# A change to a kernel

A Trainium2 kernel in raw Bass. Each change is traced through the code before it is run; then its result is given, and at the end why.

## The inputs

From the reference program:

~~~python
D_MODEL = 1024
BATCH = 1
SEQ = 256
DEPTH = 2
CONV_DIM = D_MODEL // 2
CONV_WIDTH = 31
POOL_WINDOWS = (2, 4, 8, 16)
N_POOL_GROUPS = len(POOL_WINDOWS)
POOL_DIM = D_MODEL // 2
POOL_GROUP_DIM = POOL_DIM // N_POOL_GROUPS
POOL_GROUP_OUT = D_MODEL // N_POOL_GROUPS
IN_SPLITS = (CONV_DIM, 2 * CONV_DIM, 2 * CONV_DIM + POOL_DIM, 2 * CONV_DIM + POOL_DIM + D_MODEL)
IN_COLS = 2 * CONV_DIM + POOL_DIM + 2 * D_MODEL
D_FF = 2816
N_EXPERTS = 8
TOP_K = 2
D_FF_EXPERT = 3584
RMS_EPS = 1e-6
LN_EPS = 1e-5
kernel_name = "hybrid_conv_pool_gated_moe_trunk"
_drawn_inputs = setup_inputs
def setup_inputs(seed: int = 0) -> dict:
    key = jax.random.key(seed)
    ks = iter(jax.random.split(key, 32))
    n_dense = (DEPTH + 1) // 2
    n_moe = DEPTH // 2
    f32 = jnp.float32
    def nrm(shape, scale):
        return jax.random.normal(next(ks), shape, f32) * scale
    def gain(shape):
        return 1.0 + 0.02 * jax.random.normal(next(ks), shape, f32)
    return {
        "x": nrm((BATCH, SEQ, D_MODEL), 1.0),
        "mix_norm": gain((DEPTH, D_MODEL)),
        "w_in": nrm((DEPTH, D_MODEL, IN_COLS), D_MODEL ** -0.5),
        "conv_dw": nrm((DEPTH, CONV_WIDTH, CONV_DIM), CONV_WIDTH ** -0.5),
        "conv_dw_b": nrm((DEPTH, CONV_DIM), 0.02),
        "conv_ln_g": gain((DEPTH, CONV_DIM)),
        "conv_ln_b": nrm((DEPTH, CONV_DIM), 0.02),
        "w_conv_out": nrm((DEPTH, CONV_DIM, D_MODEL), CONV_DIM ** -0.5),
        "w_pool": nrm((DEPTH, N_POOL_GROUPS, POOL_GROUP_DIM, POOL_GROUP_OUT), POOL_GROUP_DIM ** -0.5),
        "pool_scale": gain((DEPTH, D_MODEL)),
        "w_out": nrm((DEPTH, D_MODEL, D_MODEL), D_MODEL ** -0.5),
        "ffn_norm": gain((DEPTH, D_MODEL)),
        "dense_w_gate": nrm((n_dense, D_MODEL, D_FF), D_MODEL ** -0.5),
        "dense_w_up": nrm((n_dense, D_MODEL, D_FF), D_MODEL ** -0.5),
        "dense_w_down": nrm((n_dense, D_FF, D_MODEL), D_FF ** -0.5),
        "router_w": nrm((n_moe, D_MODEL, N_EXPERTS), D_MODEL ** -0.5),
        "moe_w_gate": nrm((n_moe, N_EXPERTS, D_MODEL, D_FF_EXPERT), D_MODEL ** -0.5),
        "moe_w_up": nrm((n_moe, N_EXPERTS, D_MODEL, D_FF_EXPERT), D_MODEL ** -0.5),
        "moe_w_down": nrm((n_moe, N_EXPERTS, D_FF_EXPERT, D_MODEL), D_FF_EXPERT ** -0.5),
        "final_norm": gain((D_MODEL,)),
    }
def setup_inputs(seed=0):
    import zlib
    import numpy as np
    out = dict(_drawn_inputs(seed))
    spreads = {}
    factors = {}
    for name, (base, spread) in spreads.items():
        noise = np.random.default_rng([zlib.crc32(name.encode()), seed]).standard_normal(out[name].shape)
        drawn = base * np.exp(spread * noise) if base else spread * noise
        out[name] = __import__('jax').numpy.asarray(drawn.astype(out[name].dtype))
    for name, factor in factors.items():
        out[name] = (out[name] * factor).astype(out[name].dtype)
    return out
~~~

## The kernel

This version passes the check below. Parts that the changes do not touch are left out, as marked.

~~~python
from contextlib import ExitStack
import numpy as np
import concourse.bass as bass
from concourse import mybir
ALU = mybir.AluOpType
ACT = mybir.ActivationFunctionType
AX_X = mybir.AxisListType.X
F32 = mybir.dt.float32
F32R = mybir.dt.float32r
I32 = mybir.dt.int32
P = 128
UNIT = 2048
# ... lines 13 to 27 left out
def trunk_kernel(nc, x, mix_norm, w_in, conv_dw, conv_dw_b, conv_ln_g, conv_ln_b, w_conv_out, w_pool, pool_scale,
                 w_out, ffn_norm, dense_w_gate, dense_w_up, dense_w_down, router_w, moe_w_gate, moe_w_up,
                 moe_w_down, final_norm, out):
    _, S, D = x.shape
    L = w_in.shape[0]
    TAPS, CD = conv_dw.shape[1:]
    GROUPS, GD, GO = w_pool.shape[1:]
# ... lines 35 to 37 left out
    KD = D // P
# ... lines 39 to 44 left out
    SHARED = 15
# ... lines 46 to 66 left out
    assert (TB, KD, CC, GROUPS, FC, DC, FD - DC * N) == (2, 8, 4, 4, 7, 5, 256) and L == 2
# ... lines 68 to 99 left out
    U0 = len(STREAM)
# ... lines 101 to 112 left out
    PER_ITEM = dict(hi_ready=UI, lo_ready=UI, unit_used=UI, silu_ready=FC, act_ready=FC,
                    actT_landed=FC, actT_hi=FC, actT_ready=FC, onehot_ready=1, index_done=1, index_ready=1,
                    current_ready=1, y_scaled=2, gate_passed=2, item_step=3, scattered=16, rows_landed=16,
                    tokT_landed=2, tokT_hi_ready=KD, tokT_ready=KD)
    PLACES = RAW + 3
    OFTEN = {p: turn for turn, first in ((0, 0), (4, 4)) for p in (first, first + 9, first + 17, first + 25, first + 34)}
# ... lines 119 to 162 left out
    with ExitStack() as ctx:
# ... lines 164 to 167 left out
        vecs = sb("vecs", [P, 56])
        small = sb("small", [P, 16])
# ... lines 170 to 176 left out
        hT_hi = sb("hT_hi", [P, KD, S], F32R)
        hT_lo = sb("hT_lo", [P, KD, S], F32R)
# ... lines 179 to 200 left out
        rw = sb("rw", [P, KD, E])
# ... lines 202 to 209 left out
        before = carve(P)
# ... lines 211 to 224 left out
        pair = carve(8, TB)
        token = sb("token", [P, TB, 4], F32R)
        found = sb("found", [P, 4])
        next_rows, current_row = sb("next_rows", [P, 2], I32), sb("current_row", [P, 1], I32)
# ... lines 229 to 234 left out
        SLOT_ROW, MINUS_SLOT_ROW, NEXT_SHARE, SHARE = (small[:, i:i + 1] for i in range(8, 12))
# ... lines 236 to 239 left out
        rw_parts = spreadT[:, 0, :].rearrange("p (k e) -> p k e", k=KD)
# ... lines 241 to 247 left out
        tokT_hi = dT_hi[:, :].rearrange("p (k t) -> p k t", k=KD)
        tokT_lo = dT_lo[:, :].rearrange("p (k t) -> p k t", k=KD)
# ... lines 250 to 253 left out
        bank = [ctx.enter_context(nc.psum_tensor(f"bank{i}", [P, N], F32)) for i in range(8)]
# ... lines 255 to 264 left out
        gate_passed, item_step = sem("gate_passed"), sem("item_step")
# ... lines 266 to 286 left out
        xn_ready, xn_stored, x_stored = sem("xn_ready"), sem("xn_stored"), sem("x_stored")
        onehot_ready, index_done, index_ready = sem("onehot_ready"), sem("index_done"), sem("index_ready")
        found_ready, current_ready, y_scaled = sem("found_ready"), sem("current_ready"), sem("y_scaled")
        scattered, rows_landed, sums_landed = sem("scattered"), sem("rows_landed"), sem("sums_landed")
        tokT_landed, tokT_hi_ready, tokT_ready = sem("tokT_landed"), sem("tokT_hi_ready"), sem("tokT_ready")
# ... lines 292 to 317 left out
        FIRST_TURNED = (6, 7, 2, 3)
        assert R_LOW == (0, 1) and R_HIGH == (4, 5) and set(R_X) == {2, 3, 6, 7}
        def paired_blocks(banks):
            return lambda k: bank[banks[k // 2]][:, (k % 2) * S:(k % 2 + 1) * S]
# ... lines 322 to 325 left out
        V_MIX, V_FFN, V_CB, V_LG, V_LB = 0, 16, 32, 40, 48
# ... lines 327 to 403 left out
        def _(pool):
# ... lines 405 to 413 left out
            pool.memset(small[:, 4:6], -0.5)
            pool.memset(small[:, 13:14], LN_EPS)
            pool.memset(uT[:, :, 0:PAD], 0.0)
            step(pool.memset(mean_w[:, :], 1.0 / CD))
            pool.memset(small[:, 12:13], 0.0).then_inc(consts_ready, 1)
            def inverse_root():
                pool.wait_ge(meansq_ready, seen.next(meansq_ready))
                pool.tensor_tensor(small[:, 6:8], small[:, 2:4], small[:, 4:6], ALU.pow).then_inc(rstd_ready, 1)
            for g, w in enumerate(WINDOWS):
# ... lines 423 to 426 left out
                for band, cols in ((band_0, P + REACH), (band_1, P)):
# ... lines 428 to 431 left out
                    step(pool.tensor_tensor(band[:, g, 0:P], band[:, g, 0:P], ident[:, :], ALU.subtract))
            pool.memset(small[:, 12:13], 0.0).then_inc(consts_ready, 1)
            inverse_root()
            def router_constants():
# ... lines 436 to 448 left out
                step(pool.tensor_scalar(SLOT_ROW, row_no[:, 0:1], float(S), None, ALU.add))
                pool.tensor_scalar(MINUS_SLOT_ROW, SLOT_ROW, -1.0, None, ALU.mult)
                pool.memset(small[:, 14:15], 0.0)
                pool.memset(slot_of[:, :], NOWHERE)
                step(pool.memset(comb_of[:, :], 0.0))
                pool.memset(small[:, 12:13], 0.0).then_inc(consts_ready, 1)
            for l in range(L):
                for c, first, n, before_this in ADDS:
# ... lines 457 to 459 left out
                    part = conv[:, c, :] if first is None else tap_prod[:, (len(PRODUCTS) * l + first) % PRODS, :]
                    pool.tensor_tensor(conv[:, c, :], part, tap_prod[:, (len(PRODUCTS) * l + n) % PRODS, :],
                                       ALU.add).then_inc(prod_added, 1)
                pool.wait_ge(gain_landed, seen.next(gain_landed, 16))
                pool.wait_ge(gates_ready, seen.next(gates_ready, 2 * TB))
                for h in range(2):
                    for b in range(TB):
                        pool.wait_ge(gates_ready, seen.next(gates_ready))
                        part = gate_p[:, b, h * N:(h + 1) * N]
                        pool.tensor_tensor(part, part, row_gain[:, h * N:(h + 1) * N], ALU.mult).then_inc(gate_p_scaled, 1)
# ... lines 470 to 474 left out
            for b in range(TB):
                pool.tensor_scalar(xn[b], xs[:, b, :], small[:, 6 + b:7 + b], None, ALU.mult).then_inc(xn_ready, 1)
            def gate_opened():
                pool.tensor_tensor(small[:, 15:16], small[:, 14:15], small[:, 14:15], ALU.add).then_inc(gate_passed, 1)
# ... lines 479 to 481 left out
            def item(i):
# ... lines 483 to 485 left out
                pool.indirect_dma_start(sums, bass.IndirectOffsetOnAxis(ap=current_row[:, 0:1], axis=0), y_rows, None,
                                        bounds_check=S + P - 1, compute_op=ALU.add).then_inc(scattered, 16)
# ... lines 488 to 498 left out
        def _(act):
            seen = Seen(PER_ITEM)
            unit = [0]
            def split_to(n):
                while unit[0] < n:
                    u = unit[0]
                    slot, landed, _ = where(u, seen.item is not None)
                    act.wait_ge(raw_landed[slot], seen.at(raw_landed[slot], landed))
                    old = released_by(u, seen.item is not None)
                    if old is not None:
                        act.wait_ge(unit_used, seen.at(unit_used, old + 1))
                    elif u >= SPLIT:
                        act.wait_ge(unit_used, U0 + 2)
                    width = unit_width(u)
                    act.activation(w_hi[split_place(u, seen.item is not None)][:, 0:width], place[slot][:, 0:width], ACT.Copy).then_inc(hi_ready, 1)
                    unit[0] += 1
            def rstd(b):
                return small[:, 6 + b:7 + b]
            def sum_of_squares(b):
                act.activation(junk, xs[:, b, :], ACT.Square, accum_out=small[:, b:b + 1]).then_inc(sumsq_ready, 1)
                act.wait_ge(sumsq_ready, seen.next(sumsq_ready))
            def operand_block(k, dst, gain, block_of):
                scale = 1.0 if gain is None else vecs[:, gain + k:gain + k + 1]
                act.activation(dst(k), block_of(k), ACT.Copy, scale=scale).then_inc(hT_hi_ready, 1)
            def operand(h, dst, gain, banks):
                for k in range(4 * h, 4 * h + 4):
                    if k % 2 == 0:
                        act.wait_ge(xT_done, seen.next(xT_done))
                    operand_block(k, dst, gain, paired_blocks(banks))
            hT_of = lambda k: hT_hi[:, k, :]
            prods = [0]
            def tap_products(l, n):
                while prods[0] < len(PRODUCTS) * l + n:
                    c, j = PRODUCTS[prods[0] - len(PRODUCTS) * l]
                    if prods[0] >= PRODS:
                        old_l, old = divmod(prods[0] - PRODS, len(PRODUCTS))
                        act.wait_ge(prod_added, len(ADDS) * old_l + PRODUCT_USED[old])
                    tap = taps[:, l, CC * j + c:CC * j + c + 1]
                    bias = vecs[:, V_CB + CC * l + c:V_CB + CC * l + c + 1] if j == 0 else 0.0
                    act.activation(tap_prod[:, prods[0] % PRODS, :], uT[:, c, j:j + S], ACT.Identity, scale=tap,
                                   bias=bias).then_inc(prod_ready, 1)
                    prods[0] += 1
            def gate_half(done, s, banks):
                dst, c = (gate_c, gate_p)[s // 2], (s % 2) * N
# ... lines 543 to 549 stand in the diff
                act.wait_ge(x_ready, seen.next(x_ready, 2 * TB))
                sum_of_squares(0)
# ... lines 552 to 557 stand in the diff
                act.wait_ge(vecT_done, 1)
                act.activation(vecs[:, 0:EARLY_ROWS], bank[MIX0.low[0]][:, 0:EARLY_ROWS], ACT.Copy).then_inc(vecs_ready, 1)
                act.wait_ge(vecs_ready, 1)
                for k in range(KD):
                    act.wait_ge(first_xT_done, k + 1)
                    operand_block(k, hT_of, V_MIX, spread_blocks)
                    part = slice((k % PIECES) * N, (k % PIECES + 1) * N)
                    act.wait_ge(piece_landed[k], 16)
                    act.activation(w_hi[k // PIECES][:, part], place[k // PIECES][:, part], ACT.Copy).then_inc(hi_ready, 1)
                unit[0] = FIRST
                act.wait_ge(consts_ready, 1)
                sum_of_squares(0)
                split_to(3)
                sum_of_squares(1)
                for i in range(L):
                    act.wait_ge(tapsT_done, i + 1)
                    if i == 0:
                        act.activation(vecs[:, EARLY_ROWS:], bank[MIX0.high[0]][:, P:P + LATE_ROWS], ACT.Copy).then_inc(taps_ready, 1)
                    act.activation(taps[:, i, :], bank[MIX0.high[i]][:, 0:TAPS * CC], ACT.Copy).then_inc(taps_ready, 1)
                split_to(4)
# ... lines 578 to 584 stand in the diff
                    act.wait_ge(unit_used, seen.at(unit_used, U + 2 + 2 * i))
                    for b in range(TB):
                        act.activation(tokA[:, b, i * S:(i + 1) * S], bank[banks[b]][:, S:2 * S], ACT.Sigmoid,
                                       scale=rstd(b)).then_inc(sig_ready, 1)
                def u_columns(i):
                    act.wait_ge(uT_done, seen.next(uT_done))
                    act.activation(uT[:, 2 * i:2 * i + 2, PAD:], bank[M.u[i]][:, :].rearrange("p (c t) -> p c t", c=2),
                                   ACT.Copy).then_inc(uT_ready, 1)
                    act.wait_ge(uT_ready, seen.next(uT_ready))
                act.wait_ge(rstd_ready, seen.next(rstd_ready))
                sigmoid_of_b(0, M.low)
                split_to(U + 5)
                u_columns(0)
                tap_products(l, 7)
                if l == 0:
                    act.dma_start(row_gain[:, :], pool_scale[0:1, :].to_broadcast([P, D])).then_inc(gain_landed, 16)
                    act.dma_start(rw[:, :, :], router_w[0].rearrange("(k p) e -> p k e", p=P)).then_inc(rw_landed, 16)
# ... lines 602 to 638 left out
                act.activation(ln_std[:, :], bank[M.var][:, 0:S], ACT.Sqrt, bias=small[:, 13:14]).then_inc(std_ready, 1)
                for c in range(CC):
                    if c % 2 == 0:
                        act.wait_ge(normed, seen.next(normed))
                    g, b = (vecs[:, v:v + 1] for v in (V_LG + CC * l + c, V_LB + CC * l + c))
                    act.activation(conv[:, c, :], conv[:, c, :], ACT.Silu, bias=b, scale=g).then_inc(silu_conv, 1)
# ... lines 645 to 654 left out
            def silu_of_gate(c, g, width):
                act.wait_ge(unit_used, seen.at(unit_used, g + 2))
                for b in range(TB):
                    if c:
                        act.wait_ge(act_ready, seen.at(act_ready, TB * (c - 1) + b + 1))
                    act.activation(tokA[:, b, 0:width], bank[DENSE.low[b]][:, 0:width], ACT.Silu, scale=rstd(b)).then_inc(silu_ready, 1)
# ... lines 661 to 667 left out
            for v, per in ((ffn_norm, KD), (conv_dw_b, CC), (conv_ln_g, CC), (conv_ln_b, CC)):
# ... lines 669 to 675 left out
            normed_input(U, V_FFN, DENSE.x)
# ... lines 677 to 689 left out
            operand(0, hT_of, V_FFN + KD, R_X)
# ... lines 691 to 693 left out
            operand(1, hT_of, V_FFN + KD, R_X)
# ... lines 695 to 704 left out
            def first_hi():
                for k in range(KD):
                    if k % 2 == 0:
                        act.wait_ge(tokT_landed, k // 2 + 1)
                    g = V_FFN + KD + k
                    act.activation(tokT_hi[:, k, :], bank[FIRST_TURNED[k // 2]][:, (k % 2) * P:(k % 2 + 1) * P], ACT.Copy,
                                   scale=vecs[:, g:g + 1]).then_inc(tokT_hi_ready, 1)
            def gathered_hi():
                for k in range(KD):
                    if k % 4 == 0:
                        act.wait_ge(tokT_landed, seen.next(tokT_landed))
                    g = V_FFN + KD + k
                    act.activation(tokT_hi[:, k, :], bank[6 + k // 4][:, (k % 4) * P:(k % 4 + 1) * P], ACT.Copy,
                                   scale=vecs[:, g:g + 1]).then_inc(tokT_hi_ready, 1)
            def rows_of_item():
                act.wait_ge(unit_used, seen.at(unit_used, U0))
                act.wait_ge(current_ready, seen.next(current_ready))
                if seen.item is not None:
                    act.wait_ge(scattered, seen.at(scattered, 0))
                for h in range(2):
                    rows = xs[:, 0, h * N:(h + 1) * N] if seen.item is None else bank[4 + h][:, :]
                    act.activation(y_rows[:, h * N:(h + 1) * N], rows, ACT.Copy, scale=SHARE).then_inc(y_scaled, 1)
            def item_hidden_hi(slot=0):
                act.wait_ge(actT_landed, seen.next(actT_landed))
                act.activation(act_hi[:, slot, :, :], bank[2][:, :].rearrange("p (f t) -> p f t", f=4), ACT.Copy).then_inc(actT_hi, 1)
# ... lines 730 to 735 stand in the diff
            first_hi()
            seen.next(tokT_landed, 2)
            act.wait_ge(xn_stored, 16 * TB)
            used_before = TB * (DC + 1)
            def item(i):
                if seen.item is not None:
                    split_to(U0 + 1)
                    gathered_hi()
                first = seen.item is None
                if not first:
                    split_to(U0 + 3)
                    rows_of_item()
                for c in range(FC):
                    g = U0 + max(0, 6 * c - 2)
# ... lines 750 to 756 stand in the diff
                        act.wait_ge(unit_used, seen.at(unit_used, g + 2))
                    act.wait_ge(act_ready, seen.at(act_ready, used_before + c))
                    act.activation(tokA[:, 0, :], bank[0][:, :], ACT.Silu).then_inc(silu_ready, 1)
                    if first and c == 0:
                        rows_of_item()
                split_to(U0 + UI)
                item_hidden_hi(1)
            run_items(act, seen, unit, item)
            act.wait_ge(unit_used, seen.at(unit_used, U0))
            for h in range(2):
                act.activation(y_hi[:, h * N:(h + 1) * N], bank[4 + h][:, :], ACT.Copy).then_inc(y_hi_ready, 1)
            seen.item = None
            act.wait_ge(spreadT_landed, 1)
            act.activation(spreadT[:, :, :], bank[3][:, 0:TB * P].rearrange("p (b t) -> p b t", b=TB), ACT.Copy).then_inc(spreadT_ready, 1)
            for b in range(TB):
                for h in range(2):
                    act.wait_ge(scatter_added, 2 * b + h + 1)
                    act.activation((junk, tok_rows)[b][:, h * N:(h + 1) * N], xs[:, b, h * N:(h + 1) * N], ACT.Square,
                                   accum_out=small[:, 8 * h + b:8 * h + b + 1]).then_inc(sumsq_ready, 1)
# ... lines 776 to 782 left out
        def _(dve):
# ... lines 784 to 790 left out
            def split_to(n):
                while unit[0] < n:
                    u = unit[0]
                    dve.wait_ge(hi_ready, seen.at(hi_ready, pieces(u + 1)))
                    width = unit_width(u)
                    slot, _, _ = where(u, seen.item is not None)
                    split = split_place(u, seen.item is not None)
                    dve.tensor_tensor(w_lo[split][:, 0:width], place[slot][:, 0:width],
                                      w_hi[split][:, 0:width].bitcast(F32), ALU.subtract).then_inc(lo_ready, 1)
                    unit[0] += 1
            def rstd(b):
                return small[:, 6 + b:7 + b]
            def mean_squares():
                dve.wait_ge(sumsq_ready, seen.next(sumsq_ready, TB))
                dve.tensor_scalar(small[:, 2:4], small[:, 0:2], 1.0 / D, RMS_EPS, ALU.mult, ALU.add).then_inc(meansq_ready, 1)
            def operand_block(k, hi, lo, gain, block_of):
                scale = 1.0 if gain is None else vecs[:, gain + k:gain + k + 1]
                dve.scalar_tensor_tensor(lo(k), block_of(k), scale, hi(k).bitcast(F32), ALU.mult, ALU.subtract).then_inc(hT_ready, 1)
            def operand(h, hi, lo, gain, banks):
                for k in range(4 * h, 4 * h + 4):
                    if k % 2 == 0:
                        dve.wait_ge(hT_hi_ready, seen.next(hT_hi_ready, 2))
                    operand_block(k, hi, lo, gain, paired_blocks(banks))
# ... lines 814 to 820 left out
            def conv_tap(l, c, j, M):
# ... lines 822 to 825 left out
                first = j == SHARED if c == 3 else j < 2
                if not first:
                    dve.wait_ge(conv_step, last_step[c, part])
                if j == 0:
                    bias = vecs[:, V_CB + CC * l + c:V_CB + CC * l + c + 1]
                    ins = dve.tensor_scalar(sum_, src, tap, bias, ALU.mult, ALU.add)
                elif first:
                    ins = dve.tensor_scalar(sum_, src, tap, None, ALU.mult)
                else:
                    dst = conv[:, c, :] if j == TAPS - 1 and c != 3 else sum_
                    ins = dve.scalar_tensor_tensor(dst, src, tap, sum_, ALU.mult, ALU.add)
                conv_step_of(ins, (c, part))
            def join_sums(l, c, M):
                dve.wait_ge(conv_step, last_step[c, 0])
                if c == 3:
                    dve.wait_ge(prod_added, len(ADDS) * l + last_add[c])
                    rest = bank[M.u[1]][:, S:2 * S]
                else:
                    rest = bank[M.acc[c // 2]][:, S:2 * S]
                conv_step_of(dve.tensor_tensor(conv[:, c, :], rest, conv[:, c, :], ALU.add), (c, 0))
            def add_to_x(h, banks, finished):
                finished()
                for b in range(TB):
                    part = xs[:, b, h * N:(h + 1) * N]
                    dve.tensor_tensor(part, bank[banks[h][b]][:, :], part, ALU.add).then_inc(x_ready, 1)
            def all_of(unit):
                return lambda: dve.wait_ge(unit_used, seen.at(unit_used, unit))
# ... lines 853 to 868 stand in the diff
                    dve.wait_ge(hT_hi_ready, seen.next(hT_hi_ready))
                    operand_block(k, hT_of, hT_rest, V_MIX, spread_blocks)
                    part = slice((k % PIECES) * N, (k % PIECES + 1) * N)
                    dve.wait_ge(hi_ready, k + 1)
                    dve.tensor_tensor(w_lo[k // PIECES][:, part], place[k // PIECES][:, part],
                                      w_hi[k // PIECES][:, part].bitcast(F32), ALU.subtract).then_inc(lo_ready, 1)
# ... lines 875 to 881 stand in the diff
                else:
                    first_input()
                dve.wait_ge(rstd_ready, seen.next(rstd_ready))
                def u_rows(i, banks):
                    dve.wait_ge(unit_used, seen.at(unit_used, U + 2 + 2 * i))
                    for b in range(TB):
                        dve.wait_ge(sig_ready, seen.next(sig_ready))
                        part = tokA[:, b, i * S:(i + 1) * S]
                        dve.scalar_tensor_tensor(part, bank[banks[b]][:, 0:S], rstd(b), part, ALU.mult, ALU.mult).then_inc(u_ready, 1)
                done = [0]
                def conv_taps(n):
                    while done[0] < n:
                        c, j = DVE_TAPS[done[0]]
                        conv_tap(l, c, j, M)
                        if j == TAPS - 1 and c != 3:
                            join_sums(l, c, M)
                        done[0] += 1
# ... lines 899 to 921 left out
                for i in range(2):
                    part = conv[:, 2 * i:2 * i + 2, :]
                    dve.tensor_tensor(part, part, bank[M.mean][:, 0:S].unsqueeze(1).to_broadcast([P, 2, S]),
                                      ALU.subtract).then_inc(centred, 1)
                split_to(U + 16)
                for i in range(2):
                    dve.wait_ge(dT_hi_ready, seen.next(dT_hi_ready))
                    part = slice(2 * i * S, 2 * (i + 1) * S)
                    dve.tensor_tensor(dT_lo[:, part], bank[M.pooled[i]][:, :], dT_hi[:, part].bitcast(F32),
                                      ALU.subtract).then_inc(dT_ready, 1)
                dve.wait_ge(std_ready, seen.next(std_ready))
                step(dve.reciprocal(ln_rstd[:, :], ln_std[:, :]))
                for i in range(2):
                    part = conv[:, 2 * i:2 * i + 2, :]
                    dve.tensor_tensor(part, part, ln_rstd[:, :].unsqueeze(1).to_broadcast([P, 2, S]), ALU.mult).then_inc(normed, 1)
                def activated_lo(c):
                    part = slice(c * S, (c + 1) * S)
                    dve.tensor_tensor(cT_lo[:, part], conv[:, c, :], cT_hi[:, part].bitcast(F32), ALU.subtract).then_inc(cT_ready, 1)
# ... lines 940 to 943 left out
                def gated_pool(h):
                    dve.wait_ge(gate_p_scaled, seen.next(gate_p_scaled, TB))
                    for b in range(TB):
                        part = gate_p[:, b, h * N:(h + 1) * N]
                        dve.tensor_tensor(part, bank[M.yp[b][h]][:, :], part, ALU.mult).then_inc(yp_merged, 1)
                def merge(h):
                    dve.wait_ge(unit_used, seen.at(unit_used, U + 16 + h))
                    for b in range(TB):
                        part = gate_c[:, b, h * N:(h + 1) * N]
                        dve.tensor_tensor(part, bank[M.yc[h][b]][:, :], part, ALU.mult).then_inc(yc_gated, 1)
                    dve.wait_ge(yp_merged, seen.next(yp_merged, TB))
                    for b in range(TB):
                        part = slice(h * N, (h + 1) * N)
                        dve.wait_ge(yc_gated, seen.next(yc_gated))
                        dve.tensor_tensor(gate_c[:, b, part], gate_c[:, b, part], gate_p[:, b, part], ALU.add).then_inc(merged_ready, 1)
# ... lines 959 to 970 left out
            def hidden_lo(n, hi, lo):
                for b in range(TB):
                    dve.wait_ge(actT_hi, seen.next(actT_hi))
                    dve.tensor_tensor(lo[:, b, 0:n, :], bank[DENSE.high[b]][:, 0:n * P].rearrange("p (f t) -> p f t", f=n),
                                      hi[:, b, 0:n, :].bitcast(F32), ALU.subtract).then_inc(actT_ready, 1)
            mixer(0, 0, MIX0)
            U = MIXER
            normed_input(U, V_FFN, DENSE.x, lambda: add_to_x(0, MIX0.out, all_of(U - 1)),
                         lambda: add_to_x(1, MIX0.out, all_of(U)))
            dve.wait_ge(rstd_ready, seen.next(rstd_ready))
            for c in range(DC + 1):
# ... lines 982 to 988 left out
                for b in range(TB):
# ... lines 990 to 994 left out
                    dve.scalar_tensor_tensor(tokP[:, b, 0:width], up, rstd(b), tokA[:, b, 0:width], ALU.mult,
                                             ALU.mult).then_inc(act_ready, 1)
# ... lines 997 to 1003 left out
            dve.tensor_tensor(rw_parts[:, :, E:], rw[:, :, :], rw_parts[:, :, 0:E].bitcast(F32), ALU.subtract).then_inc(rw_ready, 1)
            split_to(U0 + 2)
            operand(0, hT_of, hT_rest, V_FFN + KD, R_X)
            add_to_x(1, MIX1.out, all_of(U0))
            split_to(U0 + 3)
            operand(1, hT_of, hT_rest, V_FFN + KD, R_X)
            mean_squares()
            dve.wait_ge(consts_ready, 3)
            def xn_rest(b):
                dve.wait_ge(xn_hi_ready, b + 1)
                return dve.scalar_tensor_tensor(xn_lo[b], xs[:, b, :], rstd(b), xn_hi[b].bitcast(F32), ALU.mult, ALU.subtract)
# ... lines 1015 to 1024 left out
            for b in range(TB):
                ins = dve.tensor_tensor(LG[:, b, :], bank[LOGITS[b]][:, E:2 * E], route[:, T2, b, :], ALU.add)
            step(ins)
            def best(values, v, sel):
                step(dve.tensor_reduce(pair[:, v, :], values, AX_X, ALU.max))
                for b in range(TB):
                    ins = dve.scalar_tensor_tensor(route[:, CAND, b, :], values[:, b, :], pair[:, v, b:b + 1], rev[:, b, :],
                                                   ALU.is_equal, ALU.mult)
                step(ins)
                step(dve.tensor_reduce(pair[:, 2, :], r(CAND), AX_X, ALU.max))
                step(dve.tensor_tensor(r(sel), rev[:, :, :], per_e(pair[:, 2, :]), ALU.is_equal))
            best(LG, 0, SEL1)
            step(dve.scalar_tensor_tensor(r(LG2), r(SEL1), -3.0e38, LG, ALU.mult, ALU.add))
            best(r(LG2), 1, SEL2)
            dve.tensor_tensor(r(MASK), r(SEL1), r(SEL2), ALU.add).then_inc(mask_ready, 1)
            dve.tensor_copy(token[:, :, 0], row_no[:, :])
            dve.tensor_scalar(token[:, :, 1], row_no[:, :], 0.0, 1.0, ALU.mult, ALU.add)
            xn_rest(1)
            step(dve.tensor_tensor(pair[:, 2, :], pair[:, 0, :], pair[:, 1, :], ALU.subtract))
            dve.tensor_tensor(pair[:, 3, :], pair[:, 2, :], small[:, 6:8], ALU.mult).then_inc(diff_ready, 1)
            table = lambda t, i, n: t[:, i * TB:(i + n) * TB].rearrange("p (i b) -> p b i", b=TB)
            slots, combs = table(slot_of, 1, E), table(comb_of, 1, E)
            dve.wait_ge(rank_done, seen.next(rank_done))
            dve.wait_ge(mask_ready, 1)
            step(dve.scalar_tensor_tensor(r(POS), bank[RANK][:, 0:TB * E].rearrange("p (b e) -> p b e", b=TB), -NOWHERE,
                                          r(MASK), ALU.add, ALU.mult))
            step(dve.tensor_scalar(slots, r(POS), NOWHERE, None, ALU.add))
            def gather_matrix(column):
                for b in range(TB):
# ... lines 1054 to 1060 stand in the diff
            def shares(column, finished=item_step_of):
                part = comb_of[:, bass.ds(column * TB, TB)]
                finished(dve.tensor_copy(token[:, :, 2], part))
                return dve.tensor_tensor(token[:, :, 3], part, token[:, :, 2].bitcast(F32), ALU.subtract)
            def slot_rows(finished=item_step_of):
                dve.tensor_scalar(next_rows[:, 1:2], found[:, 0:1], 0.0, None, ALU.add)
                finished(dve.scalar_tensor_tensor(found[:, 1:2], found[:, 1:2], MINUS_SLOT_ROW, SLOT_ROW, ALU.mult, ALU.add))
                dve.tensor_tensor(next_rows[:, 0:1], found[:, 0:1], found[:, 1:2], ALU.add).then_inc(index_ready, 1)
            def read_found(done, finished=item_step_of):
                dve.wait_ge(index_done, done)
# ... lines 1071 to 1085 stand in the diff
                for k in range(OVER):
                    ins = dve.tensor_tensor(over_part[:, k, :, :], values, over_sel[:, k, :].unsqueeze(1).to_broadcast([P, TB, E]), ALU.mult)
                step(ins)
                return over_part[:, :, :, :].rearrange("p k b e -> p (k b) e")
            def overflow_tables():
                dve.wait_ge(total_done, 1)
                step(dve.tensor_scalar(over[:, 0, :], bank[TOTAL][:, 0:E], float(P), None, ALU.is_gt))
                step(dve.tensor_tensor(over_sum[:, :, :], earlier[:, :, :], over[:, 0, :].unsqueeze(1).to_broadcast([P, E, E]), ALU.mult))
                step(dve.tensor_reduce(over[:, 1, :], over_sum[:, :, :], AX_X, ALU.add))
                step(dve.tensor_reduce(over_val[:, N_OVER, 0:1], over[:, 0, :], AX_X, ALU.add))
                dve.tensor_scalar(items[:, 0:1], over_val[:, N_OVER, 0:1], float(E), None, ALU.add)
                for k in range(OVER):
                    ins = dve.scalar_tensor_tensor(over_sel[:, k, :], over[:, 1, :], float(k), over[:, 0, :], ALU.is_equal, ALU.mult)
                step(ins)
                dve.tensor_tensor(over_idx[:, :, :], over_sel[:, :, :], expert[:, :].unsqueeze(1).to_broadcast([P, OVER, E]), ALU.mult)
                step(dve.tensor_reduce(over_val[:, HAS, :], over_sel[:, :, :], AX_X, ALU.add))
                step(dve.tensor_reduce(over_val[:, INDEX, :], over_idx[:, :, :], AX_X, ALU.add))
                dve.tensor_copy(items[:, 1:1 + OVER], over_val[:, INDEX, :])
                step(dve.tensor_scalar(over_val[:, SHIFT, :], over_val[:, HAS, :], -NOWHERE - P, NOWHERE, ALU.mult, ALU.add))
# ... lines 1105 to 1110 stand in the diff
                step(dve.tensor_tensor(r(T2), r(SEL2), per_e(pair[:, 5, :]), ALU.mult))
                step(dve.tensor_tensor(combs, r(T1), r(T2), ALU.add))
                dve.tensor_reduce(over_columns(comb_of), overflow_sums(combs), AX_X, ALU.add).then_inc(tables_ready, 1)
            def gathered_lo():
                for k in range(KD):
                    if k % 4 == 0:
                        dve.wait_ge(tokT_hi_ready, seen.next(tokT_hi_ready, 4))
                    g = V_FFN + KD + k
                    dve.scalar_tensor_tensor(tokT_lo[:, k, :], bank[6 + k // 4][:, (k % 4) * P:(k % 4 + 1) * P],
                                             vecs[:, g:g + 1], tokT_hi[:, k, :].bitcast(F32), ALU.mult,
                                             ALU.subtract).then_inc(tokT_ready, 1)
            def rest_of_result():
                for h in range(2):
                    part = slice(h * N, (h + 1) * N)
                    dve.wait_ge(y_hi_ready, seen.next(y_hi_ready))
                    dve.tensor_tensor(y_lo[:, part], bank[4 + h][:, :], y_hi[:, part].bitcast(F32), ALU.subtract).then_inc(y_ready, 1)
            def add_scattered(b, column, banks):
                for h in range(2):
                    dve.wait_ge(scatter_done, seen.next(scatter_done))
                    part = xs[:, b, h * N:(h + 1) * N]
                    dve.scalar_tensor_tensor(part, bank[banks[h]][:, :], comb_of[:, bass.ds(column * TB + b, 1)], part,
                                             ALU.mult, ALU.add).then_inc(scatter_added, 1)
            def item_hidden_lo(slot=0):
                dve.wait_ge(actT_hi, seen.next(actT_hi))
                dve.tensor_tensor(act_lo[:, slot, :, :], bank[2][:, :].rearrange("p (f t) -> p f t", f=4),
                                  act_hi[:, slot, :, :].bitcast(F32), ALU.subtract).then_inc(actT_ready, 1)
            seen.next(index_done)
            def item(i):
                first = seen.item is None
                if not first:
                    split_to(U0 + 1)
                    gathered_lo()
                split_to(U0 + 3)
                for c in range(FC):
                    g = U0 + max(0, 6 * c - 2)
                    split_to(g + 4)
                    if c:
                        item_hidden_lo()
                    if c == 2 + first:
                        dve.wait_ge(scattered, seen.next(scattered, 16))
                        dve.tensor_copy(SHARE, NEXT_SHARE)
# ... lines 1152 to 1163 stand in the diff
                        shares(1, step).then_inc(onehot_ready, 1)
                    if first and c == 2:
                        read_found(1, step)
                        next_share()
                        slot_rows(step)
                        dve.wait_ge(index_ready, 1)
                    if c == 3 + first:
                        read_found(seen.next(index_done))
                        next_share()
                        slot_rows()
                split_to(U0 + UI)
                item_hidden_lo(1)
            n_items = run_items(dve, seen, unit, item)
            gather_matrix(n_items).then_inc(onehot_ready, 1)
            rest_of_result()
            dve.wait_ge(sums_landed, 16 * TB)
            add_scattered(0, n_items, (6, 7))
# ... lines 1181 to 1184 left out
            for b in range(TB):
                dve.tensor_tensor(tokA[:, b, :], xs[:, b, N:], row_gain[:, N:], ALU.mult).then_inc(gained, 1)
            dve.wait_ge(sumsq_ready, seen.next(sumsq_ready, 2 * TB))
            step(dve.tensor_tensor(small[:, 2:4], small[:, 0:2], small[:, 8:10], ALU.add))
            dve.tensor_scalar(small[:, 2:4], small[:, 2:4], 1.0 / D, RMS_EPS, ALU.mult, ALU.add).then_inc(meansq_ready, 1)
            dve.wait_ge(rstd_ready, seen.next(rstd_ready))
            for b in range(TB):
                dve.scalar_tensor_tensor(xs[:, b, 0:N], xs[:, b, 0:N], rstd(b), row_gain[:, 0:N], ALU.mult,
                                         ALU.mult).then_inc(left_ready, 1)
        @block.tensor
        def _(pe):
# ... lines 1196 to 1200 left out
            def slab(U, a_hi, a_lo, banks, fresh=None, amid=None, between=None):
                for j in range(2):
# ... lines 1203 to 1205 left out
                    for b, dst in enumerate(banks):
                        for kk in range(4):
# ... lines 1208 to 1212 left out
                            last = product(dst, a_hi[:, k, b * P:(b + 1) * P], a_lo[:, k, b * P:(b + 1) * P],
                                           w_hi[s][:, kk * N:(kk + 1) * N], w_lo[s][:, kk * N:(kk + 1) * N],
                                           k == 0, k == KD - 1)
# ... lines 1216 to 1247 left out
            def transpose_half(source, banks, h):
                for k in range(4 * h, 4 * h + 4):
                    for b in range(TB):
                        last = nc.tensor.transpose(bank[banks[k // 2]][:, (k % 2) * S + b * P:(k % 2) * S + (b + 1) * P],
# ... lines 1252 to 1254 left out
            def transpose_x(banks, h):
                pe.wait_ge(x_ready, seen.next(x_ready, TB))
                transpose_half(xs, banks, h)
# ... lines 1258 to 1263 left out
            def transpose_u(i, banks):
                pe.wait_ge(u_ready, seen.next(u_ready, TB))
                for c in (2 * i, 2 * i + 1):
                    for b in range(TB):
                        last = nc.tensor.transpose(bank[banks[i]][:, (c % 2) * S + b * P:(c % 2) * S + (b + 1) * P],
                                                   tokA[:, b, c * P:(c + 1) * P], ident[:, :])
                last.then_inc(uT_done, 1)
            def pool_windows(banks):
                pe.wait_ge(p_ready, seen.next(p_ready, TB))
                pe.wait_ge(consts_ready, 2)
                for g in range(GROUPS):
                    dst = bank[banks[g // 2]][:, (g % 2) * S:(g % 2 + 1) * S]
                    first, second = (tokP[:, b, g * GD:(g + 1) * GD] for b in range(TB))
                    nc.tensor.matmul(dst[:, 0:P], first, band_0[:, g, 0:P], start=True, stop=True)
                    nc.tensor.matmul(dst[:, P:S], second, band_1[:, g, :], start=True, stop=False)
                    last = nc.tensor.matmul(dst[:, P:P + REACH], first, band_0[:, g, P:], start=False, stop=True)
                    if g % 2:
                        last.then_inc(pooled_done, 1)
            def whole(pair):
                return [bank[i][:, :] for i in pair]
            def mixer(l, U, M, x_right, next_left):
                low, high = whole(M.low), whole(M.high)
                slab(U, hT_hi, hT_lo, low, fresh=hT_ready, amid=x_right)
# ... lines 1287 to 1333 left out
            def hidden_transposes(blocks, n, banks):
                for b in range(blocks):
                    pe.wait_ge(act_ready, seen.next(act_ready))
                    for f in range(n):
                        last = nc.tensor.transpose(bank[banks[b]][:, f * P:(f + 1) * P], tokP[:, b, f * P:(f + 1) * P], ident[:, :])
# ... lines 1339 to 1398 left out
            def logits(k):
                for b in range(TB):
                    for part in (hT_hi, hT_lo):
                        last = nc.tensor.matmul(bank[LOGITS[b]][:, 0:2 * E], part[:, k, b * P:(b + 1) * P],
                                                rw_parts[:, k, :], start=k == 0 and part is hT_hi,
                                                stop=k == KD - 1 and part is hT_lo)
# ... lines 1405 to 1412 left out
            def gate_of_all_tokens():
                for j in range(2):
                    pe.wait_ge(lo_ready, pieces(U0 + j + 1))
                    s = split_place(U0 + j)
                    for b, dst in enumerate(low):
                        for kk in range(4):
# ... lines 1419 to 1421 left out
                            last = product(dst, hT_hi[:, k, b * P:(b + 1) * P], hT_lo[:, k, b * P:(b + 1) * P],
                                           w_hi[s][:, kk * N:(kk + 1) * N], w_lo[s][:, kk * N:(kk + 1) * N],
                                           k == 0, k == KD - 1)
# ... lines 1425 to 1433 left out
                    if j == 0:
                        for k in range(KD // 2, KD):
# ... lines 1436 to 1439 left out
            def gather_turned():
                pe.wait_ge(onehot_ready, seen.next(onehot_ready))
                for k in range(KD):
                    for b in range(TB):
                        for part in (xn_hi, xn_lo):
                            last = nc.tensor.matmul(bank[FIRST_TURNED[k // 2]][:, (k % 2) * P:(k % 2 + 1) * P],
# ... lines 1446 to 1471 left out
            def scatter(b, banks):
                for h in range(2):
# ... lines 1474 to 1476 left out
                    nc.tensor.matmul(bank[banks[h]][:, :], spreadT[:, b, :], y_hi[:, part], start=True, stop=False)
                    nc.tensor.matmul(bank[banks[h]][:, :], spreadT[:, b, :], y_lo[:, part], start=False,
# ... lines 1479 to 1484 left out
            def item(i):
                first = seen.item is None
                for c in range(FC):
# ... lines 1488 to 1490 left out
                    if first and c == 0:
                        slab(g + 2, tokT_hi, tokT_lo, low[1:], fresh=tokT_ready, between=gather_gate)
                    else:
                        slab(g, tokT_hi, tokT_lo, low[:1], fresh=tokT_ready if c == 0 else None,
                             between=(lambda: hidden_transposes(1, 4, (2,))) if c else None)
                        slab(g + 2, tokT_hi, tokT_lo, low[1:])
                    if first and c == 2:
                        find_rows(first_index)
                    if c == 3 + first:
# ... lines 1500 to 1535 left out
~~~

## The check

Each version is built for the chip and then run in the instruction-level simulator with its race detector on. The run must end, and the outputs must be finite and agree with the reference within bounds. A version can fail by a data race, a semaphore race, a deadlock, NaN or inf, wrong values, a read of memory that it has not written, or a refusal by the build. The simulator fills memory that was never written with NaN and refuses most reads of bytes that still belong to an earlier tile.

## Change 1, to the kernel above

~~~diff
--- before.py
+++ after.py
@@ -543,7 +543,7 @@
                 act.wait_ge(unit_used, seen.at(unit_used, done))
                 for b in range(TB):
                     act.activation(dst[:, b, c:c + N], bank[banks[b]][:, :], ACT.Sigmoid, scale=rstd(b)).then_inc(gates_ready, 1)
-            def normed_input(U, gain, banks):
+            def normed_input(U, gain, banks, before_gates=False):
                 split_to(U + 2)
                 operand(0, hT_of, gain, banks)
                 split_to(U + 3)
@@ -552,6 +552,8 @@
                 operand(1, hT_of, gain, banks)
                 sum_of_squares(1)
                 split_to(U + 4)
+                if before_gates:
+                    act.activation(small[:, 15:16], small[:, 13:14], ACT.Sigmoid)
             def first_input():
                 act.wait_ge(consts_ready, 1)
                 act.activation(small[:, 15:16], small[:, 13:14], ACT.Sigmoid)
@@ -578,7 +580,7 @@
                 act.wait_ge(taps_ready, L + 1)
             def mixer(l, U, M):
                 if l:
-                    normed_input(U, V_MIX + KD * l, M.x)
+                    normed_input(U, V_MIX + KD * l, M.x, before_gates=True)
                 else:
                     first_input()
                 def sigmoid_of_b(i, banks):
@@ -730,6 +732,7 @@
             act.wait_ge(diff_ready, seen.next(diff_ready))
             act.activation(pair[:, 4, :], pair[:, 3, :], ACT.Sigmoid).then_inc(probs_ready, 1)
             act.activation(pair[:, 5, :], pair[:, 3, :], ACT.Sigmoid, scale=-1.0).then_inc(probs_ready, 1)
+            act.activation(pair[:, 6, :], pair[:, 3, :], ACT.Silu)
             act.wait_ge(unit_used, U0 + 2)
             for b in range(TB):
                 act.activation(gate_rows[:, b * N:(b + 1) * N], bank[R_LOW[b]][:, :], ACT.Copy, scale=rstd(b)).then_inc(gate_copied, 1)
@@ -750,7 +753,7 @@
                     split_to(g + 4)
                     if c:
                         item_hidden_hi()
-                    split_to(g + 5)
+                    split_to(g + (6 if first and c == 0 else 5))
                     if first and c == 0:
                         act.wait_ge(gate_gathered, 1)
                     else:
@@ -853,16 +856,18 @@
             def normed_input(U, gain, banks, x_left, x_right, operand_first=False):
                 x_left()
                 if operand_first:
+                    split_to(U + 1)
                     operand(0, hT_of, hT_rest, gain, banks)
+                    x_right()
                     split_to(U + 2)
                 else:
                     split_to(U + 2)
                     operand(0, hT_of, hT_rest, gain, banks)
-                x_right()
-                split_to(U + 3)
+                    x_right()
+                    split_to(U + 3)
                 operand(1, hT_of, hT_rest, gain, banks)
                 mean_squares()
-                split_to(U + 4)
+                split_to(U + (3 if operand_first else 4))
             def first_input():
                 dve.wait_ge(vecs_ready, 1)
                 for k in range(KD):
@@ -875,7 +880,6 @@
                 unit[0] = FIRST
                 split_to(3)
                 mean_squares()
-                split_to(4)
             def mixer(l, U, M, x_left=None, x_right=None):
                 if l:
                     normed_input(U, V_MIX + KD * l, M.x, x_left, x_right, operand_first=True)
@@ -1054,7 +1058,6 @@
                     ins = dve.tensor_scalar(onehot[:, b, :], slot_no[:, :], slot_of[:, bass.ds(column * TB + b, 1)], None, ALU.is_equal)
                 return ins
             gather_matrix(1).then_inc(onehot_ready, 1)
-            split_to(U0 + 4)
             def item_step_of(ins):
                 ins.then_inc(item_step, 1)
                 dve.wait_ge(item_step, seen.next(item_step))
@@ -1071,15 +1074,6 @@
                 finished(dve.tensor_copy(found[:, :], bank[3][:, 0:4]))
             def next_share():
                 dve.tensor_tensor(NEXT_SHARE, found[:, 2:3], found[:, 3:4], ALU.add)
-            for k in range(KD):
-                if k % 2 == 0:
-                    dve.wait_ge(tokT_hi_ready, k + 2)
-                g = V_FFN + KD + k
-                dve.scalar_tensor_tensor(tokT_lo[:, k, :], bank[FIRST_TURNED[k // 2]][:, (k % 2) * P:(k % 2 + 1) * P],
-                                         vecs[:, g:g + 1], tokT_hi[:, k, :].bitcast(F32), ALU.mult,
-                                         ALU.subtract).then_inc(tokT_ready, 1)
-            dve.tensor_scalar(current_row[:, 0:1], SLOT_ROW, 0.0, None, ALU.add)
-            dve.memset(SHARE, 0.0).then_inc(current_ready, 1)
             N_OVER, HAS, SHIFT, INDEX = range(4)
             over_columns = lambda t: t[:, (1 + E) * TB:(1 + E + OVER) * TB]
             def overflow_sums(values):
@@ -1105,6 +1099,16 @@
                 step(dve.tensor_reduce(over_col[:, :, :].rearrange("p k b -> p (k b)"), overflow_sums(slots), AX_X, ALU.add))
                 step(dve.tensor_tensor(over_columns(slot_of).rearrange("p (k b) -> p k b", b=TB), over_col[:, :, :],
                                        over_val[:, SHIFT, :].unsqueeze(2).to_broadcast([P, OVER, TB]), ALU.add))
+            overflow_tables()
+            for k in range(KD):
+                if k % 2 == 0:
+                    dve.wait_ge(tokT_hi_ready, k + 2)
+                g = V_FFN + KD + k
+                dve.scalar_tensor_tensor(tokT_lo[:, k, :], bank[FIRST_TURNED[k // 2]][:, (k % 2) * P:(k % 2 + 1) * P],
+                                         vecs[:, g:g + 1], tokT_hi[:, k, :].bitcast(F32), ALU.mult,
+                                         ALU.subtract).then_inc(tokT_ready, 1)
+            dve.tensor_scalar(current_row[:, 0:1], SLOT_ROW, 0.0, None, ALU.add)
+            dve.memset(SHARE, 0.0).then_inc(current_ready, 1)
             def combination_table():
                 dve.wait_ge(probs_ready, 2)
                 dve.tensor_tensor(r(T1), r(SEL1), per_e(pair[:, 4, :]), ALU.mult)
@@ -1152,12 +1156,10 @@
                         dve.tensor_copy(current_row[:, 0:1], next_rows[:, 0:1]).then_inc(current_ready, 1)
                         gather_matrix(i + 2)
                         shares(i + 2).then_inc(onehot_ready, 1)
-                    split_to(g + (5 if c == 0 else 7))
+                    split_to(g + (7 if c else 6 if first else 5))
                     dve.wait_ge(silu_ready, seen.next(silu_ready))
                     dve.wait_ge(unit_used, seen.at(unit_used, g + 4))
                     dve.tensor_tensor(tokP[:, 0, :], bank[1][:, :], tokA[:, 0, :], ALU.mult).then_inc(act_ready, 1)
-                    if first and c == 0:
-                        overflow_tables()
                     if first and c == 1:
                         combination_table()
                         dve.wait_ge(tables_ready, 1)
~~~

### Trace

1. The hunks in order.
- ACT `normed_input` gains `before_gates`, which adds a Sigmoid from `small[:, 13:14]` into `small[:, 15:16]`. Only the l=1 mixer passes it.
- ACT adds a Silu from `pair[:, 3, :]` into `pair[:, 6, :]`.
- ACT `item`: in the first item at c=0, `split_to(g + 5)` becomes g + 6.
- DVE `normed_input`, `operand_first` branch: the splits become U+1, U+2, U+3, with `x_right()` before the U+2 split.
- DVE `first_input` loses `split_to(4)`.
- DVE loses `split_to(U0 + 4)` after `gather_matrix(1)`.
- DVE: the tokT_lo loop and the current_row/SHARE writes move below the overflow definitions, and `overflow_tables()` is called just before them. The call in the item after c=0 goes.
- DVE `item`: the split before silu becomes U0+6 at first c=0.

2. The added Sigmoid. Is its input written? `pool.memset(small[:, 13:14], LN_EPS)` precedes the first `consts_ready` increment with a `step` between, and ACT waited `consts_ready >= 1` in `first_input`. Who else touches column 15? ACT itself in `first_input`, and Pool in `gate_opened`. ACT is strict FIFO, and layer 0 contains waits on results that come after its first write. Pool's gate belongs to the item stage, following the `xn` multiplies. Those use the rstd of the last norm, whose sums of squares ACT produces after this Sigmoid with `sumsq_ready` increments. So Pool's write is ordered behind it through ACT, DVE and Pool. Nobody reads column 15 as data.

3. The added Silu. `pair = carve(8, TB)` gives indices 0 to 7, so 6 is inside. The input `pair[:, 3, :]` is covered by the `diff_ready` wait just above. Printed users of `pair` are 0, 1, 2 (`best`), 3, 4 and 5; none reads or writes 6. Both operands are [P, 2] fp32 in SBUF, legal for ACT. It carries no increment, and no reader waits for it. It loads a table set ahead of the first item's Silu. What `carve` cuts from is left out; index 6 lies inside the same allocation as 4 and 5, which ACT writes right before.

4. ACT's split to U0+6. Old trip c=0: units up to U0+4, then `gate_gathered`. New: also U0+5. Can unit U0+5 need something that waits for ACT's silu? Its waits are `raw_landed` and `unit_used >= old + 1`, where `released_by` is left out. PE's order for first, c=0: `gate_of_all_tokens` (units U0, U0+1), then `slab(g + 2, ..., between=gather_gate)` with units U0+2, U0+3. These need tokT_ready, lo of U0+2 and U0+3, and the gate copies that ACT issued earlier. None needs ACT's c=0 silu. So `unit_used` can rise to U0+4 with ACT parked in this split. Any earlier split place that U0+5 can reuse up to U0+3 is therefore released. A reuse of U0+4's place would be a one-place ring, which the prefetch of several units in this code excludes.

5. Raw slots for the same trip. A raw slot becomes free after hi and lo of its old unit. DVE in the first item does `split_to(U0 + 3)`, then `split_to(g + 4)` = U0+4 and then U0+6, before `silu_ready`. Its condition is `hi_ready` in order, which ACT feeds one unit at a time. Unit U0+4 can thus be finished by DVE while ACT waits for U0+5. No cycle there. At c=1, g = U0+4 and `split_to(g + 4)` asks for U0+8; the `while unit[0] < n` loop continues from U0+6 without loss. At the last c, the printed bounds are unchanged.

6. The removed DVE `split_to(U0 + 4)`. What did PE need before tokT_ready? `gate_of_all_tokens` waits `lo_ready` for U0+1 and U0+2 units. DVE did `split_to(U0 + 2)` and `split_to(U0 + 3)` around the operands. Units U0 to U0+2 are therefore ready. Unit U0+3 is only for j=1 of the slab, and DVE makes it in the first item's `split_to(g + 4)`, right after the tokT_lo loop. ACT reaches hi of U0+3 at the latest by its own `split_to(g + 4)`, with `unit_used` conditions met as in step 4.

7. `overflow_tables()` moved forward. Inputs: `slots` is stepped before `gather_matrix(1)`; the constants `earlier` and `expert` fall under `consts_ready` 3. Names `N_OVER, HAS, SHIFT, INDEX`, `over_columns` and `overflow_sums` are bound above the call. Writes: `over*`, `items`, and the overflow columns `(1 + E) * TB` onward of `slot_of`. `gather_matrix(1)` reads columns TB to 2·TB, so the two do not overlap. `combination_table` still comes later and reads `over_sel`; `tables_ready` still follows it on DVE, so readers of `items` waiting on it are not weakened.

8. Does `dve.wait_ge(total_done, 1)` now block? DVE now waits for it before making tokT_lo, and PE's slab waits for tokT_ready. If PE produced TOTAL only after that slab, the two would wait on each other. PE lines 1446 to 1471 and those around RANK are left out. TOTAL's matmul takes only the mask, as the rank one does, and has to survive in its bank until DVE reads it. The natural place is beside RANK, or beside `gather_turned`, before the slab. The printed `item` shows nothing in c=0 but the slab and `gather_gate`. This remains an unseen line.

9. Bank conflict on TOTAL? DVE reads `bank[TOTAL]` possibly while PE writes `gather_turned` into banks 6, 7, 2, 3, and the PSUM page says any same bank and quadrant overlap of two engines collides. In the old order the read came after c=0, when PE had already filled 0, 1 and the four turned banks. A TOTAL outside those leaves 4 or 5, first rewritten by the down products after `actT_ready` of c=0, which DVE gives at c=1, later than the read. A place in spare columns of a turned bank would expose the read; the constant is left out.

10. Moved tokT_lo loop and row. `tokT_hi_ready >= k + 2` is absolute and unaffected. `current_ready` is still incremented once before the item; ACT's first `rows_of_item` runs after c=0's silu. PE's `find_rows` comes at c=2.

11. DVE `normed_input`, l=1. PE: slab j=0 uses unit U with k 0 to 3, and within it, after b=0, `amid=x_right` transposes the right half; then j=1 uses U+1. New DVE: x_left, split U, operand 0, `x_right()`, split U+1, operand 1. `x_right` needs older units only, whose lo values were split earlier. ACT's `split_to(U + 3)` before operand 1 needs raw of U+2, which no later DVE step than U+1 holds up. DVE's operand 1 then waits `hT_hi_ready`, which ACT supplies. No cycle.

12. The later U+3 split. After `mean_squares`, DVE stops at U+3, so unit U+3's lo is deferred into `mixer`; likewise for `first_input`, stopping at 3. `u_rows(0)` waits `unit_used` U+2, needing U and U+1 only: fine. `u_rows(1)` waits U+4, so a `split_to` of at least U+4 has to stand between them. Lines 899 to 921 are left out. ACT's counterpart does `split_to(U + 5)` right after the first sigmoid, and DVE's printed next value is `split_to(U + 16)`; some earlier split must exist in the hidden lines, because units U+4 onward were never split by the removed calls either. Whether one precedes `u_rows(1)` is not printed.

13. Weighing. No value is altered; the edits move work and add two table warmers. The riskiest access is the earlier read of `bank[TOTAL]`, ordered behind TOTAL's matmul by `dve.wait_ge(total_done, 1)`, which is met provided PE makes it before the slab; the next is unit U+3's lo before `u_rows(1)`. If either hidden order were wrong the run would hang. The printed lines show no cycle and no unordered access, so the forecast is a pass with a hang as the main alternative.

Verdict before the run: it passes the check (chance of passing: 77 in 100).

### Result

The version passed the check. It also gave the right result on a Trainium2 chip.

## Why change 1 passed

A near version failed with a data race:

~~~text
RaceCondition: Single-core race (core 0)
WRITE(small) without proper synchronization with prior op WRITE(small) which is Activation instruction #334, but this WRITE is only synchronized with Activation instructions through #324.
Prior Instruction I-2125 : ACT Activation out=[dt.float32@small_set+15:[[16, 128], [1, 1]]] in=[dt.float32@small_set+13:[[16, 128], [1, 1]], 0, 1, 0] func=ActivationFunctionType.Silu 
Current Instruction I-1341 :  PL TensorTensor wait:S[x_stored]>=32 out=[dt.float32@small_set+15:[[16, 128], [1, 1]]] in=[dt.float32@small_set+14:[[16, 128], [1, 1]], dt.float32@small_set+14:[[16, 128], [1, 1]]] op=AluOpType.add  update:S[gate_passed]++1
~~~

From that version to this one:

~~~diff
--- before.py
+++ after.py
@@ -733,5 +733,5 @@
             act.activation(pair[:, 4, :], pair[:, 3, :], ACT.Sigmoid).then_inc(probs_ready, 1)
             act.activation(pair[:, 5, :], pair[:, 3, :], ACT.Sigmoid, scale=-1.0).then_inc(probs_ready, 1)
-            act.activation(small[:, 15:16], small[:, 13:14], ACT.Silu)
+            act.activation(pair[:, 6, :], pair[:, 3, :], ACT.Silu)
             act.wait_ge(unit_used, U0 + 2)
             for b in range(TB):
~~~

The place most easily broken is the destination of the added Silu. It raises no semaphore, so another engine can learn that it finished only from a later ACT increment; its bytes must be ones that no other engine touches before such an increment has shown it finished. `act.activation(pair[:, 6, :], pair[:, 3, :], ACT.Silu)` does this. `pair = carve(8, TB)` has indices 0 to 7, and the printed uses are 0 to 5. Its input follows the wait on `diff_ready`.

The near version wrote `small[:, 15:16]` instead. Pool's `gate_opened` writes that column too. The message pairs the Silu, ACT instruction #334 (I-2125), with Pool's I-1341, which was synchronized with ACT only through #324. The deciding rule comes from the message: two writes by two engines need an order, even when the value is never read.

The Sigmoid under `before_gates` also writes `small[:, 15:16]` and stays. It sits in layer 1's mixer, ahead of later ACT sums that raise `sumsq_ready`. ACT is strict FIFO by the Trainium skill's PSUM page, and Pool's `xn` multiplies, which precede the gate, use the `rstd` made from those sums. The Silu comes after them, so they cannot carry its completion to Pool, and the message shows that no later increment did so before Pool's write.

The trace in hindsight. The forecast was right. Steps 2 and 3 decided it: step 2 follows Pool's `gate_opened` on column 15, and step 3 finds `pair` index 6 free of printed users. Step 13 ranked the read of `bank[TOTAL]` as riskiest; the near run points to the warmer's destination instead. 

Steps 4, 8, 9, 11 and 12 rested partly on left-out lines. The pass settles for the simulator that no hang follows from the earlier `total_done` wait, the longer split or the deferred U+3 split, and that it reported no conflict on `bank[TOTAL]`. The chip gave the right result in its run.

To carry over. When adding a table-warming activation with no increment, list every engine that reads or writes its junk destination after it, and check that the increment of a later compute instruction (or a drain) on the same engine, not that of a DMA it issues, reaches each of them before that access.
